# A change to a kernel

A Trainium2 kernel in raw Bass. Each change is traced through the code before it is run; then its result is given, and at the end why.

## The inputs

From the reference program:

~~~python
D_MODEL = 1024
BATCH = 1
SEQ = 2048
DEPTH = 2
DEC_BATCH = 8
DEC_SEQ = 1
PAST_LEN = 8192
PAGE_SIZE = 128
MIX_WIDTH = D_MODEL
A_HEADS = 8
A_HEAD_DIM = MIX_WIDTH // 2 // A_HEADS
A_WIDTH = A_HEADS * A_HEAD_DIM
Q_BLOCK = 128
B_GROUPS = 8
B_WIDTH = MIX_WIDTH - A_WIDTH
B_GROUP_DIM = B_WIDTH // B_GROUPS
B_CHUNK = 128
C_HEADS = 4
C_WIDTH = MIX_WIDTH
C_HEAD_DIM = C_WIDTH // C_HEADS
C_CHUNK = 128
CONV_W = 4
N_ATTN_LAYERS = (DEPTH + 1) // 2
N_MLSTM_LAYERS = DEPTH // 2
EVEN_COLS = 4 * A_WIDTH + A_HEADS + 3 * B_WIDTH
ODD_COLS = 3 * C_WIDTH + 2 * C_HEADS
EPS = 1e-6
kernel_name = "fox_gmlp_mlstm_hybrid_step"
F32 = jnp.float32
~~~

The reference program's inputs, by name, type and shape:

~~~text
x_prompt: float32 [1, 2048, 1024]
x_sample: float32 [8, 1, 1024]
cache_k: float32 [1, 640, 128, 8, 64]
cache_v: float32 [1, 640, 128, 8, 64]
cache_logf: float32 [1, 640, 128, 8]
state_c: float32 [1, 8, 4, 256, 256]
state_n: float32 [1, 8, 4, 256]
state_m: float32 [1, 8, 4]
state_conv: float32 [1, 8, 3, 1024]
page_table: int32 [8, 64]
norm_g: float32 [2, 1024]
final_g: float32 [1024]
even_w_in: float32 [1, 1024, 3592]
even_b_f: float32 [1, 8]
gmlp_ln_g: float32 [1, 512]
gmlp_ln_b: float32 [1, 512]
gmlp_w_s: float32 [1, 8, 128, 128]
gmlp_b_s: float32 [1, 8, 128]
even_w_out: float32 [1, 1024, 1024]
odd_w_in: float32 [1, 1024, 3080]
odd_b_i: float32 [1, 4]
odd_b_f: float32 [1, 4]
conv_w: float32 [1, 4, 1024]
conv_b: float32 [1, 1024]
mlstm_w_q: float32 [1, 4, 256, 256]
mlstm_w_k: float32 [1, 4, 256, 256]
mlstm_w_v: float32 [1, 4, 256, 256]
mlstm_norm_g: float32 [1, 1024]
mlstm_skip: float32 [1, 1024]
odd_w_out: float32 [1, 1024, 1024]
~~~

## The kernel

This version passes the check below. Parts that the changes do not touch are left out, as marked.

~~~python
import concourse.bass as bass
from concourse import mybir
from contextlib import ExitStack
F32 = mybir.dt.float32
BF16 = mybir.dt.bfloat16
I32 = mybir.dt.int32
ALU = mybir.AluOpType
ACT = mybir.ActivationFunctionType
AX = mybir.AxisListType
P = 128
D = 1024
KC = D // P
# ... lines 13 to 17 left out
AH, AD = 8, 64
# ... lines 19 to 37 left out
        self.sem, self.names = sem, names
# ... lines 39 to 42 left out
class Scope:
# ... lines 44 to 51 left out
    def sb(self, name, shape, dt=F32):
        return self.stack.enter_context(self.nc.sbuf_tensor(f"{self.tag}_{name}", shape, dt))
    def ps(self, name, shape=(P, 512), dt=F32):
        return self.stack.enter_context(self.nc.psum_tensor(f"{self.tag}_{name}", list(shape), dt))
    def sem(self, name):
        self.taken.append(self.nc.alloc_semaphore(name=f"{self.tag}_{name}"))
        return self.taken[-1]
    def sems(self, names):
        return {n: self.sem(n) for n in names.split()}
def even_project(nc, io, keep):
    with ExitStack() as stack:
# ... lines 63 to 97 left out
        with ExitStack() as st2:
# ... lines 99 to 101 left out
            const = s2.sem("const")
# ... lines 103 to 127 left out
            def _(pool):
                nc.gpsimd.memset(keep["ident"][:], 0.0).then_inc(const, 1)
                nc.gpsimd.memset(keep["ones"][:], 1.0).then_inc(const, 1)
# ... lines 131 to 160 left out
            def _(act):
# ... lines 162 to 177 left out
                nc.scalar.activation(xT[0][:, :, 0:NB], TR[0][:, 0:KC * NB].rearrange("p (k b) -> p k b", b=NB), ACT.Copy).then_inc(step.sem, 1)
# ... lines 179 to 188 left out
                nc.scalar.activation(v_sb[0:NB, :], part("v"), ACT.Copy).then_inc(step.sem, 1)
# ... lines 190 to 244 left out
        with ExitStack() as st2:
# ... lines 246 to 306 left out
            def _(act):
# ... lines 308 to 315 left out
                def turn_out(t, slot):
                    wait_stage(act, st["turned"], t)
                    wait_stage(act, st["p_v"], t, back=2)
                    for h in range(2):
                        op = nc.scalar.activation(xT[slot][:, 4 * h:4 * h + 4, :], TR[h][:].rearrange("p (g t) -> p g t", g=4), ACT.Copy)
# ... lines 321 to 323 left out
                def body(t, pair, r, last):
                    if not last:
# ... lines 326 to 335 left out
                    nc.scalar.activation(thb[:], BANK["zb"][:], ACT.Tanh, scale=0.5).then_inc(st["a_zb"], 1)
                    wait_stage(act, st["p_za"], t)
                    wait_stage(act, st["gza"], t, back=1)
                    nc.scalar.activation(tha[:], BANK["za"][:], ACT.Tanh, scale=0.5).then_inc(st["a_za"], 1)
                    for n, buf, scale in (("q", q_sb, AD ** -0.5), ("k", k_sb, 1.0), ("v", v_sb, 1.0)):
                        wait_stage(act, st[f"p_{n}"], t)
                        wait_dma(act, out[n], t, back=1)
                        nc.scalar.activation(buf[:], BANK[n][:], ACT.Copy, scale=scale).then_inc(st[f"a_{n}"], 1)
                        wait_stage(act, st[f"a_{n}"], t)
                        act.dma_start(io[f"{n}_prompt"][bass.ds(t * P, P), :], buf[:]).then_inc(out[n], 16)
                    if not last:
# ... lines 347 to 351 left out
            def _(dve):
# ... lines 353 to 366 left out
                def body(t, pair, r, last):
# ... lines 368 to 374 left out
                    def total(g):
# ... lines 376 to 378 left out
                        first = r * 32 + 2 * g
                        dst = keep["scores"][:, bass.ds(pair, 1), :, first:first + 2].rearrange("p a h g -> p (a g) h")
                        op = nc.vector.tensor_reduce(dst, kpage[i][:].rearrange("p j (h d) -> p j h d", h=AH), AX.X, ALU.add)
                        op.then_inc(fr[i], 1)
                    def tile_ops():
                        if not last:
# ... lines 385 to 387 left out
                        if not last:
# ... lines 389 to 430 left out
            def _(pe):
# ... lines 432 to 440 left out
                def body(t, pair, r, last):
# ... lines 442 to 458 left out
                    if not last:
# ... lines 460 to 467 left out
def decode_softmax(nc, io, keep):
    HG = AH * PAGES
    with ExitStack() as st:
        s = Scope(nc, st, "dm")
        rows = s.sb("rows", [P, 4, D])
# ... lines 473 to 487 left out
        rows_in = [s.sem(f"rows{i}") for i in range(4)]
# ... lines 489 to 513 left out
        def _(pool):
            for i in range(4):
                pool.indirect_dma_start(out=rows[:, i, :], out_offset=None, in_=io["cache_logf"],
# ... lines 517 to 523 left out
        def _(act):
# ... lines 525 to 527 left out
            nc.scalar.activation(pz[:], pz[:], ACT.Exp, scale=-1.0)
            nc.scalar.activation(sz[:], sz[:], ACT.Exp, scale=-1.0).then_inc(gate.sem, 1)
            gate.wait(act, "ln")
            nc.scalar.activation(pz[:], pz[:], ACT.Ln, bias=1.0)
            nc.scalar.activation(sz[:], sz[:], ACT.Ln, bias=1.0).then_inc(gate.sem, 1)
            def copy_out(i):
                act.wait_ge(turned, i + 1)
                for h in range(2):
                    dst = lf[:, 2 * i:2 * i + 2, 256 * h:256 * h + 256].rearrange("p b (h g) -> p h b g", h=4)
                    op = nc.scalar.activation(dst, B[2 * i + h][:].rearrange("p (h b g) -> p h b g", h=4, b=2), ACT.Copy)
# ... lines 538 to 540 left out
            nc.scalar.activation(keep["negc"][:].rearrange("p t h -> p h t"), B[7][:, 0:P].rearrange("p (h t) -> p h t", t=NT), ACT.Copy, scale=-1.0).then_inc(gate.sem, 1)
            for i in range(1, 4):
                copy_out(i)
            for i in range(4):
                act.wait_ge(lowered, i + 1)
                nc.scalar.activation(flat(i), flat(i), ACT.Exp).then_inc(exped, 1)
            act.wait_ge(best_step, 3)
            nc.scalar.activation(keep["s_self"][:], keep["s_self"][:], ACT.Exp).then_inc(exped, 1)
        @block.vector
        def _(dve):
# ... lines 551 to 565 left out
            def scan(i):
# ... lines 567 to 571 left out
                nc.vector.tensor_tensor(heads(rows[:, i, :]), l3[:, :, PAGES - 1:PAGES].to_broadcast([P, 2 * AH, PAGES]), l3, ALU.subtract).then_inc(shifted, 1)
# ... lines 573 to 605 left out
        def _(pe):
            def turn(i):
                pe.wait_ge(rows_in[i], 16)
                for h in range(AH):
                    op = nc.tensor.transpose(B[2 * i + h // 4][:, (h % 4) * P:(h % 4 + 1) * P], rows[:, i, h:D:AH], keep["ident"][:])
                op.then_inc(turned, 1)
            def suffix(i):
                pe.wait_ge(copied, i + 1)
                pe.wait_ge(shifted, i + 1)
                for j in range(2):
                    b = 2 * i + j
                    nc.tensor.matmul(B[b][:], keep["after"][:], lf[:, b, :], start=True, stop=False)
                    nc.tensor.matmul(B[b][:], keep["ones"][:], rows[:, i, HG * j:HG * j + HG], start=False, stop=True).then_inc(summed, 1)
            turn(0)
            gate.wait(pe, "cum")
            nc.tensor.matmul(B[6][:, 0:NB * AH], keep["ones"][0:NB, :], each[:].rearrange("p b h -> p (b h)"), start=True, stop=True)
            nc.tensor.matmul(B[7][:, 0:P], keep["upto"][:], plf_h[:].rearrange("p h t -> p (h t)"), start=True, stop=False)
            nc.tensor.matmul(B[7][:, 0:P], keep["ones"][:], pincl[:], start=False, stop=True).then_inc(gate.sem, 1)
# ... lines 624 to 634 left out
            nc.tensor.matmul(B[2][:, 0:NB * AH], keep["ones"][0:NB * AH, :], diag[:], start=True, stop=True).then_inc(peak.sem, 1)
def attend(nc, io, keep):
    with ExitStack() as st:
        s = Scope(nc, st, "at")
        w_out, w_in = keep["w_out"], keep["w_out_in"]
        HP = AH // 2
        GR = SEQ // 512
        UN = GR * HP
        RING = 5
        KT = s.sb("KT", [P, HP, SEQ])
        QT = [s.sb(f"QT{i}", [P, 512]) for i in range(3)]
        V = s.sb("V", [P, NT, AW])
        yA = [s.sb(f"yA{i}", [P, HP, 512]) for i in range(2)]
        yB = s.sb("yB", [P, KC - HP, 512])
        PT = [s.sb(f"PT{i}", [P, 2, 512]) for i in range(3)]
        stage = [s.sb(f"stage{i}", [P, AW]) for i in range(4)]
        xh = [s.sb(f"xh{i}", [P, 512]) for i in range(2)]
        vpage = [s.sb(f"vpage{i}", [P, 2, AW]) for i in range(RING)]
        acc = s.sb("acc", [P, 2, AW])
        rc = s.sb("rc", [P, 512])
        mT = [s.sb(f"mT{i}", [P, 512], BF16) for i in range(2)]
        cT = s.sb("cT", [P, SEQ], BF16)
        cpc = PT[0][:].rearrange("p a n -> p (a n)").bitcast(BF16).rearrange("p (t c) -> p t c", c=P)
# ... lines 658 to 663 stand in the diff
        mpart = s.sb("mpart", [P, 4, 2, GR])
        nm = s.sb("nm", [P, 4, 2])
        pages = s.sb("pages", [NB, PAGES], I32)
        S1 = s.ps("S1", (P, 2, 512))
        S2 = s.ps("S2", (P, 2, 512))
        O, Z, Y, T = (s.ps(n) for n in "OZYT")
        const, c_const = s.sem("const"), s.sem("c_const")
        pages_in = s.sem("pages_in")
        staged = [s.sem(f"staged{i}") for i in range(4)]
        v_in = [s.sem(f"v_in{i}") for i in range(GR)]
        vp_in = [s.sem(f"vp_in{i}") for i in range(RING)]
        x_got = [s.sem(f"x_got{i}") for i in range(2)]
        x_put = [s.sem(f"x_put{i}") for i in range(2)]
# ... lines 677 to 682 stand in the diff
        projected, h_ready = s.sem("projected"), s.sem("h_ready")
        weighed, scaled, added = s.sem("weighed"), s.sem("scaled"), s.sem("added")
        def count(u):
            return 4 * (u // HP + 1)
        first = [0]
        for u in range(UN):
            first.append(first[-1] + count(u))
        STEPS = first[UN]
        TAIL = 8
        unit_of = [u for u in range(UN) for _ in range(count(u))]
        def slot1(n):
            u = unit_of[n]
            qi, b = divmod(n - first[u], u // HP + 1)
            return u, qi, b, 512 if b < u // HP else (qi + 1) * P
        def slot2(i):
            u = unit_of[i]
            j = i - first[u]
            lo = P * max(0, j - 4 * (u // HP))
            return u, j, lo, 512 - lo
        p1_end = []
        for u in range(UN):
            window = count(u) - 1
            for n in range(count(u)):
                ahead = count(u + 1) if u + 1 < UN else 0
                p1_end.append(first[u + 1] + min(ahead, -(-(n + 1) * ahead // window)))
        y_at = [range(0) for _ in range(STEPS + TAIL)]
        for g in range(GR - 1):
            start, room = first[4 * (g + 1)] + 3, 2 * count(4 * (g + 1)) - 3
# ... lines 711 to 713 left out
        for k in range(TAIL):
            y_at[STEPS + k] = range(8 * (GR - 1) + k, 8 * (GR - 1) + k + 1)
        turns = [("k", t, 0) for t in range(4)] + [("c", g, 0) for g in range(GR)] + [("q", u, 0) for u in range(2)] + [("m", 0, 0)]
        t_end = [len(turns)]
        def pe_us(i):
            if i >= STEPS:
                return 7.2
            n = slot2(i)[3]
            p1 = p1_end[i] - (p1_end[i - 1] if i else first[1])
            return (n * 2.1 + n * 3.4) / 1000 + 0.3 + 1.2 * p1 + 7.1 * len(y_at[i])
        spare = [max(0.0, pe_us(i) - (1.2 * (p1_end[i] - (p1_end[i - 1] if i else first[1])) if i < STEPS else 0) - 0.7 * len(y_at[i]))
                 for i in range(STEPS + TAIL)]
        total, so_far, pair_end = sum(spare[:-1]), 0.0, []
        PAIRS = NB * PAGES // 2
        for i in range(STEPS + TAIL):
            so_far += spare[i]
            pair_end.append(min(PAIRS, round(PAIRS * so_far / total)))
        pair_step = [next(i for i in range(STEPS + TAIL) if pair_end[i] > k) for k in range(PAIRS)]
        by_act = [k for k in range(PAIRS) if k % 4 == 2 and pair_step[k] >= 4 and k % 32]
        act_no = {k: n for n, k in enumerate(by_act)}
        dve_no, seen = [], 0
        for k in range(PAIRS):
            dve_no.append(seen)
            seen += k % 32 != 0 and k not in act_no
        scale_at = [[] for _ in range(STEPS + TAIL)]
        at = 0
        for k in by_act:
            for j in range(2):
                at = max(at, pair_step[k] - 2 + j, pair_step[k - RING] + ((k - RING) % 32 == 31))
                assert at <= pair_step[k]
                scale_at[at].append((k, j))
        assert all(pair_step[k + RING] > pair_step[k] for k in range(31, PAIRS - RING, 32))
        done_seq = 0
        for i in range(STEPS + TAIL):
            here = []
            if i < STEPS:
                u, j = slot2(i)[:2]
                g, hp = u // HP, u % HP
                events = [("q", u + 2, 0)] if u + 2 < UN else []
                if hp == 0:
                    events = [("x", 4 * g + t, 0) for t in range(4)] + events
                elif hp < 3 and g + 1 < GR:
# ... lines 756 to 762 stand in the diff
            turns += here
            t_end.append(len(turns))
            if i < STEPS and i + 1 == first[unit_of[i] + 1] and unit_of[i] + 1 < UN:
                turns.append(("m", unit_of[i] + 1, 0))
                t_end[-1] = len(turns)
        while done_seq < NB:
            turns.append(("d", done_seq, 0))
            done_seq += 1
        TE = len(turns)
        d_turn = {a: e for e, (kind, a, _) in enumerate(turns) if kind == "d"}
        m_turn = {a: e for e, (kind, a, _) in enumerate(turns) if kind == "m"}
        x_turn = {(a, h): e for e, (kind, a, h) in enumerate(turns) if kind == "x"}
        q_turn = {a: e for e, (kind, a, _) in enumerate(turns) if kind == "q"}
        k_turn = {a: e for e, (kind, a, _) in enumerate(turns) if kind == "k"}
        loads = [e for e, (kind, _, _) in enumerate(turns) if kind in "kqx"]
        load_no = {e: n for n, e in enumerate(loads)}
# ... lines 779 to 784 left out
        def _(sp):
            sp.dma_start(pages[:], io["page_table"]).then_inc(pages_in, 16)
            def stage_in(n):
                kind, t, half = turns[loads[n]]
                if n >= 4:
                    sp.wait_ge(turned, loads[n - 4] + 1)
                if kind == "q":
                    g, hp = t // HP, t % HP
                    sp.dma_start(stage[n % 4][:].rearrange("p (t c) -> p t c", t=4),
                                 io["q_prompt"][512 * g:512 * g + 512, P * hp:P * hp + P].rearrange("(t p) c -> p t c", p=P)).then_inc(staged[n % 4], 16)
                else:
                    source = {"k": io["k_prompt"], "x": io["mix_scratch"][:, AW * half:AW * half + AW]}[kind]
# ... lines 797 to 813 left out
            for i in range(STEPS + TAIL):
                while got < len(loads) and loads[got] < t_end[min(i + 3, STEPS + TAIL)]:
                    stage_in(got)
                    got += 1
                if i % 8 == 0 and 1 <= i // 8 < GR:
                    values_in(i // 8)
                for k in range(min(PAIRS, (pair_end[i - 1] if i else 0) + RING * (i > 0)), min(PAIRS, pair_end[i] + RING)):
                    page_pair(k)
        @block.gpsimd
# ... lines 823 to 828 stand in the diff
            pool.wait_ge(const, 3)
            n = 3
            for hh in range(2):
                rows = slice(64 * hh, 64 * hh + 64)
                for half in range(2):
                    nc.gpsimd.affine_select(out=m_qk[rows, half, :], in_=m_qk[rows, half, :], compare_op=ALU.is_ge, fill=NEG,
                                            base=-64 * half, pattern=[[1, P]], channel_multiplier=-1).then_inc(const, 1)
                    nc.gpsimd.affine_select(out=m_kq[rows, half, :], in_=m_kq[rows, half, :], compare_op=ALU.is_ge, fill=NEG,
                                            base=64 * half, pattern=[[-1, P]], channel_multiplier=1).then_inc(const, 1)
                    n += 2
                for hp in range(HP):
                    nc.gpsimd.affine_select(out=sel[rows, hp, :], in_=ones_bf[rows, :], compare_op=ALU.is_ge, fill=0.0,
                                            base=-3 * hp, pattern=[[0, P]], channel_multiplier=1).then_inc(const, 1)
                    n += 1
            pool.wait_ge(const, n)
            for hh in range(2):
                rows = slice(64 * hh, 64 * hh + 64)
# ... lines 846 to 851 stand in the diff
                pool.dma_start(xh[y % 2][:], io["x_prompt"][(y // 2) * P:(y // 2 + 1) * P, 512 * (y % 2):512 * (y % 2) + 512]).then_inc(x_got[y % 2], 16)
            residual_in(0)
            residual_in(1)
            for y in range(2 * NT):
                pool.wait_ge(h_ready, y + 1)
                pool.dma_start(io["h1"][(y // 2) * P:(y // 2 + 1) * P, 512 * (y % 2):512 * (y % 2) + 512], xh[y % 2][:]).then_inc(x_put[y % 2], 16)
# ... lines 858 to 861 left out
        @block.scalar
        def _(act):
            def evacuate(e):
                kind, a, half = turns[e]
                act.wait_ge(turned, e + 1)
                if kind == "d":
# ... lines 868 to 873 stand in the diff
                    nc.scalar.activation(cT[:, 512 * a:512 * a + 512], T[:], ACT.Copy).then_inc(evac, 1)
                else:
                    at = slice((a % 4) * P, (a % 4 + 1) * P)
                    if kind == "x" and a // 4 >= 2 - half:
                        act.wait_ge(projected, 8 * (a // 4 - 1 + half))
                    if kind == "k":
                        dst = KT[:, :, a * P:(a + 1) * P]
                    else:
                        dst = yB[:, :, at] if half else yA[(a // 4) % 2][:, :, at]
                    nc.scalar.activation(dst, T[:].rearrange("p (k n) -> p k n", k=4), ACT.Copy).then_inc(evac, 1)
            def exp(i):
                u, j, lo, n = slot2(i)
                act.wait_ge(k_scored, 2 * (i + 1))
                if i >= 3:
                    act.wait_ge(used, 2 * (i - 2))
# ... lines 889 to 901 stand in the diff
                    part = vpage[k % RING][:, j, h * AD:(h + 1) * AD]
                    p = 2 * (k % 32) + j
                    op = nc.scalar.activation(part, part, ACT.Copy, scale=keep["scores"][:, k // 32, h, p:p + 1])
                op.then_inc(scaled, 1)
# ... lines 906 to 919 stand in the diff
                for k, j in scale_at[i]:
                    scale_page(k, j)
            for e in range(t_end[STEPS + TAIL], TE):
                evacuate(e)
        @block.vector
        def _(dve):
            by_pair = lambda ap: ap.rearrange("p t (b a) -> p t a b", a=2)
            c_piece = lambda n: cpc.rearrange("p t (a c) -> p t a c", a=2)[:, :, :, n:3 * HP:3]
# ... lines 928 to 939 left out
            def maximum(n):
                u, qi, b, width = slot1(n)
                dve.wait_ge(q_scored, 2 * (n + 1))
                if n == first[u] and u:
                    dve.wait_ge(lowered, u)
                nc.vector.tensor_reduce(mpart[:, qi, :, b], S1[:, :, 0:width], AX.X, ALU.max).then_inc(maxed, 1)
                if n + 1 == first[u + 1]:
                    limit(u)
            def limit(u):
                g = u // HP
                dve.wait_ge(maxed, first[u + 1])
# ... lines 951 to 965 left out
            def gate(u):
                g, hp = u // HP, u % HP
                rows = yA[g % 2][:, hp, :]
                dve.wait_ge(used, 2 * first[u + 1])
                dve.wait_ge(evac, x_turn[4 * g + 3, 0] + 1)
                nc.vector.scalar_tensor_tensor(rows, O[:], 0.5, rows, ALU.mult, ALU.mult).then_inc(o_free, 1)
            def normalise(u):
                rows = yA[(u // HP) % 2][:, u % HP, :]
                dve.wait_ge(o_free, u + 1)
                dve.wait_ge(inverted, u + 1)
                nc.vector.tensor_tensor(rows, rows, rc[:], ALU.mult).then_inc(gated, 1)
            def page_pair(k):
                b = k // 32
                w = keep["scores"][:, b, :, 2 * (k % 32):2 * (k % 32) + 2].rearrange("p h j -> p j h").unsqueeze(3).to_broadcast([P, 2, AH, AD])
                split = lambda ap: ap.rearrange("p j (h d) -> p j h d", h=AH)
                here = vpage[k % RING][:]
                dve.wait_ge(vp_in[k % RING], 32 * (k // RING + 1))
                if k % 32 == 0:
                    if b:
                        dve.wait_ge(added, k)
                    nc.vector.tensor_tensor(split(acc[:]), split(here), w, ALU.mult).then_inc(added, 1)
                else:
                    if k in act_no:
                        dve.wait_ge(scaled, 2 * (act_no[k] + 1))
                    else:
                        nc.vector.tensor_tensor(split(here), split(here), w, ALU.mult).then_inc(weighed, 1)
                        dve.wait_ge(weighed, dve_no[k] + 1)
                    dve.wait_ge(added, k)
                    nc.vector.tensor_tensor(here if k % 32 == 31 else acc[:], acc[:], here, ALU.add).then_inc(added, 1)
# ... lines 995 to 998 left out
            for n in range(first[1]):
                maximum(n)
            for i in range(STEPS + TAIL):
                if i < STEPS:
                    todo = list(range(p1_end[i - 1] if i else first[1], p1_end[i]))
                    for n in todo[:1]:
# ... lines 1005 to 1012 stand in the diff
                    gate(UN - 1)
                    normalise(UN - 1)
                for k in range(pair_end[i - 1] if i else 0, pair_end[i]):
                    page_pair(k)
                for y in y_at[i]:
                    residual(y)
        @block.tensor
        def _(pe):
            halves = (slice(0, 64), slice(64, 128))
            def turn(e):
                kind, a, half = turns[e]
                if e:
                    pe.wait_ge(evac, e)
                if kind == "d":
                    pe.wait_ge(added, 32 * (a + 1))
# ... lines 1028 to 1033 stand in the diff
                        op = nc.tensor.matmul(T[:, t * P:(t + 1) * P], pc[:, t, :], keep["ident_bf"][:], start=True, stop=True)
                elif kind == "c":
                    pe.wait_ge(c_split, 5)
                    for t in range(4):
                        op = nc.tensor.matmul(T[:, t * P:(t + 1) * P], cpc[:, 4 * a + t, :], keep["ident_bf"][:], start=True, stop=True)
                else:
                    n = load_no[e]
                    pe.wait_ge(staged[n % 4], 16 * (n // 4 + 1))
                    for c in range(4):
                        op = nc.tensor.transpose(T[:, c * P:(c + 1) * P], stage[n % 4][:, c * P:(c + 1) * P], keep["ident"][:])
                op.then_inc(turned, 1)
            def score_queries(n):
                u, qi, b, width = slot1(n)
                g, hp = u // HP, u % HP
                if n == first[u]:
                    pe.wait_ge(evac, max(q_turn[u], k_turn[4 * g + 3]) + 1)
# ... lines 1050 to 1053 left out
                for hh, rows in enumerate(halves):
                    nc.tensor.matmul(S1[:, hh, 0:width], QT[u % 3][rows, qi * P:(qi + 1) * P], KT[rows, hp, 512 * b:512 * b + width],
                                     start=True, stop=False, skip_group_check=True)
                for hh, rows in enumerate(halves):
                    op = nc.tensor.matmul(S1[:, hh, 0:width], sel[rows, hp, :], cT[rows, 512 * b:512 * b + width],
                                          start=False, stop=True, skip_group_check=True)
                    if b < g:
                        op.then_inc(q_scored, 1)
                if b == g:
                    for half in range(2):
                        for hh, rows in enumerate(halves):
                            op = nc.tensor.matmul(S1[:, hh, qi * P + 64 * half:qi * P + 64 * half + 64], m_qk[rows, half, :],
                                                  keep["ident_bf"][rows, 64 * hh:64 * hh + 64], start=False, stop=True, skip_group_check=True)
                            if half == 1:
                                op.then_inc(q_scored, 1)
            def score_keys(i):
                u, j, lo, n = slot2(i)
                g, hp = u // HP, u % HP
                if i:
                    pe.wait_ge(exped, 2 * i)
                for hh, rows in enumerate(halves):
                    nc.tensor.matmul(S2[:, hh, 0:n], KT[rows, hp, j * P:(j + 1) * P], QT[u % 3][rows, lo:512],
                                     start=True, stop=False, skip_group_check=True)
                if j >= 4 * g:
                    for half in range(2):
                        for hh, rows in enumerate(halves):
                            nc.tensor.matmul(S2[:, hh, 64 * half:64 * half + 64], m_kq[rows, half, :],
                                             keep["ident_bf"][rows, 64 * hh:64 * hh + 64], start=False, stop=False, skip_group_check=True)
                if j == 0:
                    pe.wait_ge(evac, m_turn[u] + 1)
                for hh, rows in enumerate(halves):
                    nc.tensor.matmul(S2[:, hh, 0:n], ones_bf[rows, :], mT[u % 2][rows, lo:512],
                                     start=False, stop=True, skip_group_check=True).then_inc(k_scored, 1)
            def product(i):
                u, j, lo, n = slot2(i)
# ... lines 1089 to 1095 stand in the diff
                last = j == count(u) - 1
# ... lines 1097 to 1105 stand in the diff
                if y == 0:
                    pe.wait_ge(w_in, 16 * KC)
                if y % 8 == 0:
                    pe.wait_ge(gated, HP * (g + 1))
                    pe.wait_ge(evac, x_turn[4 * g + 3, 1] + 1)
                    if g == GR - 1:
                        pe.wait_ge(exped, 2 * STEPS)
                        pe.wait_ge(maxed, STEPS)
# ... lines 1114 to 1116 left out
                for k in range(KC):
                    op = nc.tensor.matmul(y_bank(y), (yA[g % 2] if k < HP else yB)[:, k % HP, (t % 4) * P:(t % 4 + 1) * P], w_out[:, k, 512 * m:512 * m + 512], start=k == 0, stop=k == KC - 1)
# ... lines 1119 to 1121 left out
            for n in range(first[1]):
                score_queries(n)
            turn(t_end[0] - 1)
            for i in range(STEPS):
                score_keys(i)
                todo = list(range(p1_end[i - 1] if i else first[1], p1_end[i]))
                for n in todo[:1]:
                    score_queries(n)
                here = list(range(t_end[i], t_end[i + 1]))
                for e in here:
# ... lines 1132 to 1139 left out
                for e in here:
                    if turns[e][0] == "m":
                        turn(e)
            product(STEPS - 1)
            for i in range(STEPS, STEPS + TAIL):
# ... lines 1145 to 1148 left out
            for e in range(t_end[STEPS + TAIL], TE):
                turn(e)
        main.close()
        with ExitStack() as st2:
# ... lines 1153 to 1155 left out
            picked = rc[0:NB, 64:64 + NB * AH].rearrange("p (b h) -> p b h", b=NB)
            total = rc[0:NB, 192:192 + AH]
            attT = rc[:, 0:4 * NB].rearrange("p (c b) -> p c b", b=NB)
            rows, xs, vs, own = yA[0][0:NB, 0:2, :].rearrange("p a n -> p (a n)"), yA[1][0:NB, 0:2, :].rearrange("p a n -> p (a n)"), stage[0][0:NB, :], stage[1][0:NB, :]
            sT = PT[0][:, 0, 0:KC * NB].rearrange("p (k b) -> p k b", b=NB)
# ... lines 1161 to 1163 left out
            def _(sp):
                sp.dma_start(rows, io["s_mixed"]).then_inc(load, 16)
# ... lines 1166 to 1171 left out
            def _(act):
                step.wait(act, "yT")
                nc.scalar.activation(sT, Y[:, 0:KC * NB].rearrange("p (k b) -> p k b", b=NB), ACT.Copy).then_inc(step.sem, 1)
            @block.vector
            def _(dve):
                nc.vector.tensor_copy(attT, keep["s_dec"][:, 0:4 * NB].rearrange("p (b c) -> p c b", c=4)).then_inc(step.sem, 1)
                step.wait(dve, "pick")
                nc.vector.tensor_tensor(picked, Z[0:NB, 0:NB * AH].rearrange("p (b h) -> p b h", b=NB),
# ... lines 1180 to 1188 left out
                nc.vector.tensor_tensor(v3(own), v3(vs), keep["s_self"][:].unsqueeze(2).to_broadcast([NB, AH, AD]), ALU.mult).then_inc(step.sem, 1)
                step.wait(dve, "add_v")
                nc.vector.tensor_tensor(own, own, T[0:NB, :], ALU.add).then_inc(step.sem, 1)
                step.wait(dve, "norm")
                nc.vector.tensor_tensor(v3(own), v3(own), total.unsqueeze(2).to_broadcast([NB, AH, AD]), ALU.mult).then_inc(step.sem, 1)
                step.wait(dve, "gate")
                nc.vector.scalar_tensor_tensor(rows[:, 0:AW], own, 0.5, rows[:, 0:AW], ALU.mult, ALU.mult).then_inc(step.sem, 1)
# ... lines 1196 to 1198 left out
            def _(pe):
                step.wait(pe, "turn")
                nc.tensor.matmul(Z[0:NB, 0:NB * AH], keep["ones"][:, 0:NB], keep["w_sum"][:], start=True, stop=True)
                for c in range(4):
                    op = nc.tensor.transpose(T[0:NB, c * P:(c + 1) * P], attT[:, c, :], keep["ident"][:])
                op.then_inc(step.sem, 1)
                step.wait(pe, "turn_y")
                for k in range(KC):
                    op = nc.tensor.transpose(Y[:, k * NB:(k + 1) * NB], rows[:, k * P:(k + 1) * P], keep["ident"][0:NB, 0:NB])
# ... lines 1208 to 1213 left out
def mlstm(nc, io, keep):
    with ExitStack() as st:
# ... lines 1216 to 1228 left out
        with ExitStack() as st2:
# ... lines 1230 to 1274 left out
            def tiles(eng, body):
                body(0, first=True)
                with eng.Fori(1, NT - 1) as t:
                    body(t)
                body(NT - 1, last=True)
# ... lines 1280 to 1283 left out
            def _(sp):
# ... lines 1285 to 1291 left out
                for sem, lo, hi in ((w_first, 0, CW), (w_z, CW, 2 * CW), (w_o, 2 * CW, 3 * CW)):
                    for k in range(KC):
                        sp.dma_start(w[:, k, lo:hi], io["odd_w_in"][k * P:(k + 1) * P, lo:hi]).then_inc(sem, 16)
                sp.dma_start(wv[:], io["w_v"].rearrange("h (c p) e -> p h c e", p=P)).then_inc(w_v, 16)
                def body(t, first=False, last=False):
                    if not last:
# ... lines 1298 to 1313 left out
            def _(pool):
# ... lines 1315 to 1333 left out
                def body(t, first=False, last=False):
                    if not last:
# ... lines 1336 to 1341 left out
            def _(act):
# ... lines 1343 to 1356 left out
                def turn_out(t):
                    wait_stage(act, q["p_xT"], t)
                    wait_stage(act, q["p_o"], t, back=1)
                    for m in range(2):
                        op = nc.scalar.activation(xT[:, 4 * m:4 * m + 4, :], B[4 + m][:].rearrange("p (k n) -> p k n", k=4), ACT.Copy)
# ... lines 1362 to 1365 left out
                for j, dst in enumerate((wqT, wkT)):
                    for h in range(CH):
                        op = nc.scalar.activation(dst[h // 2][:, h % 2, :, :], B[4 * j + h][:].rearrange("p (e d) -> p e d", e=2), ACT.Copy)
                op.then_inc(wT_copied, 1)
                act.wait_ge(g_made, 1)
                for h in range(CH):
                    op = nc.scalar.activation(G[:, h, :, :], B[h][:].rearrange("p (c d) -> p c d", c=2), ACT.Copy)
# ... lines 1373 to 1375 left out
                def body(t, first=False, last=False):
# ... lines 1377 to 1381 left out
                    nc.scalar.activation(e4[:], e4[:], ACT.Exp, scale=-1.0).then_inc(q["a_e"], 1)
                    wait_stage(act, q["a_e"], t)
                    nc.scalar.activation(e4[:], e4[:], ACT.Ln, bias=1.0).then_inc(q["a_ln"], 1)
# ... lines 1385 to 1387 left out
                    if first:
                        act.wait_ge(const, 1)
                    for m in range(2):
                        op = nc.scalar.activation(xcT[:, 4 * m:4 * m + 4, 3:P + 3], k4(B[m][:]), ACT.Copy)
# ... lines 1392 to 1394 left out
                    for c in range(KC):
                        op = nc.scalar.activation(cv[:, c, :], xcT[:, c, 3:P + 3], ACT.Identity, bias=cb[:, c:c + 1], scale=cw[:, c, 3:4])
                    op.then_inc(q["a_cv0"], 1)
                    if not last:
                        square(t + 1)
                    wait_stage(act, q["d_cv2"], t)
                    nc.scalar.activation(th[:], cv[:], ACT.Tanh, scale=0.5).then_inc(q["a_th"], 1)
                    wait_stage(act, q["p_z"], t)
                    wait_dma(act, y_stored, t, back=1)
                    for m in range(2):
                        op = nc.scalar.activation(sz[:, 512 * m:512 * m + 512], B[6 + m][:], ACT.Tanh, scale=0.5)
# ... lines 1406 to 1408 left out
                    for m in range(2):
                        op = nc.scalar.activation(tho[:, 512 * m:512 * m + 512], B[m][:], ACT.Tanh, scale=0.5)
# ... lines 1411 to 1413 left out
                    for m in range(2):
                        op = nc.scalar.activation(va[:, 2 * m:2 * m + 2, 0:CD], B[4 + m][:].rearrange("p (h v) -> p h v", h=2), ACT.Copy)
# ... lines 1416 to 1419 left out
                    for h in range(CH):
                        op = nc.scalar.activation(wt[:, h, :], B[3][:, h * P:(h + 1) * P], ACT.Exp, bias=gg[:, h:h + 1], scale=-1.0)
                    op.then_inc(q["a_w"], 1)
                    wait_stage(act, q["d_dd"], t)
                    nc.scalar.activation(dd[:], dd[:], ACT.Exp).then_inc(q["a_dd"], 1)
                    wait_stage(act, q["p_u"], t)
                    wait_stage(act, q["p_inter"], t, back=1, per_tile=4)
                    for m in range(2):
                        op = nc.scalar.activation(uT[:, 4 * m:4 * m + 4, :], k4(B[6 + m][:]), ACT.Copy, scale=0.5 * CD ** -0.5)
# ... lines 1429 to 1432 left out
                    for h in range(CH):
                        op = nc.scalar.activation(kw[:, h * CD:(h + 1) * CD], B[h // 2][:, (h % 2) * CD:(h % 2 + 1) * CD], ACT.Identity, scale=wlh[:, h:h + 1])
                    op.then_inc(q["a_kw"], 1)
                    if not last:
                        turn_out(t + 1)
                    for h in range(CH):
                        wait_stage(act, q["p_inter"], t, per_tile=4, nth=h + 1)
                        wait_stage(act, q["d_num"], t, back=1, per_tile=4)
                        nc.scalar.activation(inter[:, h, :], B[INTER[h]][:, 0:A1], ACT.Identity, scale=dd[:, h:h + 1]).then_inc(q["a_inter"], 1)
# ... lines 1442 to 1552 left out
            def _(pe):
# ... lines 1554 to 1577 left out
                def body(t, first=False, last=False):
# ... lines 1579 to 1601 left out
                    nc.tensor.matmul(B[2][:, 12:16], keep["ones"][:], lf[:], start=True, stop=True)
                    nc.tensor.matmul(B[2][0:CH, 16:17], lf[:], keep["ones"][:, 0:1], start=True, stop=True).then_inc(q["p_cum"], 1)
# ... lines 1604 to 1667 left out
        with ExitStack() as st2:
# ... lines 1669 to 1760 left out
            def _(act):
# ... lines 1762 to 1764 left out
                nc.scalar.activation(xT[:], B[0][:, 0:KC * NB].rearrange("p (k b) -> p k b", b=NB), ACT.Copy).then_inc(step.sem, 1)
# ... lines 1766 to 1774 left out
                nc.scalar.activation(e4[:], e4[:], ACT.Exp, scale=-1.0).then_inc(step.sem, 1)
                step.wait(act, "ln")
                nc.scalar.activation(e4[:], e4[:], ACT.Ln, bias=1.0).then_inc(step.sem, 1)
                step.wait(act, "edd")
                nc.scalar.activation(dd[:], dd[:], ACT.Exp).then_inc(step.sem, 1)
                step.wait(act, "cth")
                nc.scalar.activation(th, acc[:], ACT.Tanh, scale=0.5).then_inc(step.sem, 1)
                step.wait(act, "cT")
                nc.scalar.activation(cT[:], B[0][:, 0:KC * NB].rearrange("p (k b) -> p k b", b=NB), ACT.Copy, scale=0.5)
                nc.scalar.activation(xcT[:], B[0][:, KC * NB:2 * KC * NB].rearrange("p (k b) -> p k b", b=NB), ACT.Copy).then_inc(step.sem, 1)
# ... lines 1785 to 1889 left out
            def _(pe):
# ... lines 1891 to 1921 left out
                nc.tensor.matmul(B[7][:, 0:NB * CH], keep["ones"][0:NB, :], ad[:].rearrange("p b h -> p (b h)"), start=True, stop=True).then_inc(step.sem, 1)
# ... lines 1923 to 1940 left out
def finish(nc, io, keep, w, w_in):
    LAST = NT
    with ExitStack() as st:
# ... lines 1944 to 1950 left out
        T = [s.ps(f"T{i}") for i in range(4)]
        O = [s.ps(f"O{i}") for i in range(4)]
# ... lines 1953 to 2103 left out
        keep = {
            "ident": g.sb("ident", [P, P]), "ones": g.sb("ones", [P, P]),
            "upto": g.sb("upto", [P, P]), "after": g.sb("after", [P, P]),
            "mask_bf": g.sb("mask_bf", [P, P], BF16), "maskT_bf": g.sb("maskT_bf", [P, P], BF16),
            "ident_bf": g.sb("ident_bf", [P, P], BF16), "minus_half": g.sb("minus_half", [P, 1]),
            "half": g.sb("half", [P, 1]),
# ... lines 2110 to 2147 left out
~~~

## The check

Each version is built for the chip and then run in the instruction-level simulator with its race detector on. The run must end, and the outputs must be finite and agree with the reference within bounds. A version can fail by a data race, a semaphore race, a deadlock, NaN or inf, wrong values, a read of memory that it has not written, or a refusal by the build. The simulator fills memory that was never written with NaN and refuses most reads of bytes that still belong to an earlier tile.

## Change 1, to the kernel above

~~~diff
--- before.py
+++ after.py
@@ -658,6 +658,7 @@
         pc = s.sb("pc", [P, 4, P], BF16)
         sel = s.sb("sel", [P, HP, P], BF16)
         ones_bf = s.sb("ones_bf", [P, P], BF16)
+        join = [s.sb(f"join{i}", [P, P]) for i in range(2)]
         m_qk = s.sb("m_qk", [P, 2, P], BF16)
         m_kq = s.sb("m_kq", [P, 2, P], BF16)
         cres = s.sb("cres", [P, NT, 2, HP])
@@ -677,6 +678,7 @@
         q_scored, maxed = s.sem("q_scored"), s.sem("maxed")
         lowered, limited = s.sem("lowered"), s.sem("limited")
         c_split, w_summed = s.sem("c_split"), s.sem("w_summed")
+        joined = s.sem("joined")
         k_scored, exped, used = s.sem("k_scored"), s.sem("exped"), s.sem("used")
         turned, evac = s.sem("turned"), s.sem("evac")
         o_free, z_free, inverted, gated = s.sem("o_free"), s.sem("z_free"), s.sem("inverted"), s.sem("gated")
@@ -756,7 +758,11 @@
                     events = [("k", 4 * g + 2 + 2 * hp + t, 0) for t in range(2)] + events
                 if hp >= 2:
                     events = events + [("x", 4 * g + 2 * hp - 4 + t, 1) for t in range(2)]
+                if j == 1 and u:
+                    here.append(("z", u - 1, 0))
                 here += events[j * len(events) // count(u):(j + 1) * len(events) // count(u)]
+            elif i == STEPS:
+                here.append(("z", UN - 1, 0))
             while done_seq < NB and i and pair_end[i - 1] >= 32 * (done_seq + 1):
                 here.append(("d", done_seq, 0))
                 done_seq += 1
@@ -823,6 +829,8 @@
         def _(pool):
             nc.gpsimd.memset(cpc, 0.0).then_inc(c_const, 1)
             nc.gpsimd.memset(pc[:], 0.0).then_inc(c_const, 1)
+            for i in range(2):
+                nc.gpsimd.memset(join[i][:], 0.0).then_inc(joined, 1)
             nc.gpsimd.memset(ones_bf[:], 1.0).then_inc(const, 1)
             nc.gpsimd.memset(m_qk[:], 0.0).then_inc(const, 1)
             nc.gpsimd.memset(m_kq[:], 0.0).then_inc(const, 1)
@@ -846,6 +854,14 @@
                 for hp in range(HP):
                     nc.gpsimd.affine_select(out=sel[rows, hp, :], in_=sel[rows, hp, :], compare_op=ALU.is_ge, fill=0.0,
                                             base=3 * hp + 2, pattern=[[0, P]], channel_multiplier=-1).then_inc(const, 1)
+            pool.wait_ge(const, 3 + 8 + 16)
+            n = 2
+            for i in range(2):
+                for strip in range(2 + 2 * i):
+                    hh = strip % 2
+                    pool.wait_ge(joined, n)
+                    n += 1
+                    nc.gpsimd.memset(join[i][32 * strip:32 * strip + 1, 64 * hh:64 * hh + 64], 1.0).then_inc(joined, 1)
             def residual_in(y):
                 if y >= 2:
                     pool.wait_ge(x_put[y % 2], 16 * (y // 2))
@@ -868,6 +884,10 @@
                     nc.scalar.activation(keep["s_dec"][:, 4 * a:4 * a + 4], T[:, 0:4], ACT.Copy).then_inc(evac, 1)
                 elif kind == "m":
                     nc.scalar.activation(mT[a % 2][:], T[:], ACT.Copy).then_inc(evac, 1)
+                elif kind == "z":
+                    nc.scalar.activation(rc[:], T[:], ACT.Ln).then_inc(evac, 1)
+                    act.wait_ge(evac, e + 1)
+                    nc.scalar.activation(rc[:], rc[:], ACT.Exp, scale=-1.0).then_inc(inverted, 1)
                 elif kind == "q":
                     nc.scalar.activation(QT[a % 3][:], T[:], ACT.Copy).then_inc(evac, 1)
                 elif kind == "c":
@@ -889,13 +909,12 @@
                 for hh in range(2):
                     h = 2 * (u % HP) + hh
                     nc.scalar.activation(PT[i % 3][:, hh, 0:n], S2[:, hh, 0:n], ACT.Exp, bias=keep["negc"][:, j, h:h + 1]).then_inc(exped, 1)
-            def invert(u):
+            def sums_out(u):
                 act.wait_ge(used, 2 * first[u + 1])
                 if u:
                     act.wait_ge(gated, u)
-                nc.scalar.activation(rc[:], Z[:], ACT.Ln).then_inc(z_free, 1)
-                act.wait_ge(z_free, u + 1)
-                nc.scalar.activation(rc[:], rc[:], ACT.Exp, scale=-1.0).then_inc(inverted, 1)
+                strips = slice(0, P) if u >= HP else slice(0, 64)
+                nc.scalar.activation(rc[strips, :], Z[strips, :], ACT.Copy).then_inc(z_free, 1)
             def scale_page(k, j):
                 act.wait_ge(vp_in[k % RING], 32 * (k // RING + 1))
                 for h in range(AH):
@@ -906,14 +925,14 @@
             for e in range(t_end[0]):
                 evacuate(e)
             for i in range(STEPS):
-                if i > 1 and i - 1 == first[unit_of[i - 1]]:
-                    invert(unit_of[i - 1] - 1)
                 exp(i)
+                if i and i == first[unit_of[i]]:
+                    sums_out(unit_of[i] - 1)
                 for e in range(t_end[i], t_end[i + 1]):
                     evacuate(e)
                 for k, j in scale_at[i]:
                     scale_page(k, j)
-            invert(UN - 1)
+            sums_out(UN - 1)
             for i in range(STEPS, STEPS + TAIL):
                 for e in range(t_end[i], t_end[i + 1]):
                     evacuate(e)
@@ -1005,8 +1024,8 @@
                         maximum(n)
                     if i and i == first[unit_of[i]]:
                         gate(unit_of[i] - 1)
-                    if i > 1 and i - 1 == first[unit_of[i - 1]]:
-                        normalise(unit_of[i - 1] - 1)
+                    if i > 2 and i - 2 == first[unit_of[i - 2]]:
+                        normalise(unit_of[i - 2] - 1)
                     for n in todo[1:]:
                         maximum(n)
                 elif i == STEPS:
@@ -1028,6 +1047,13 @@
                     for c in range(4):
                         for j in range(2):
                             op = nc.tensor.matmul(T[:, c:c + 1], vpage[(32 * a + 31) % RING][:, j, c * P:(c + 1) * P], keep["ones"][:, 0:1], start=j == 0, stop=j == 1, skip_group_check=True)
+                elif kind == "z":
+                    pe.wait_ge(z_free, a + 1)
+                    pe.wait_ge(joined, 8)
+                    if a < HP:
+                        op = nc.tensor.matmul(T[:], join[0][0:64, :], rc[0:64, :], start=True, stop=True)
+                    else:
+                        op = nc.tensor.matmul(T[:], join[1][:], rc[:], start=True, stop=True)
                 elif kind == "m":
                     pe.wait_ge(limited, 5 * (a + 1))
                     for t in range(4):
@@ -1089,7 +1115,6 @@
                 hp = u % HP
                 if j == 0 and u:
                     pe.wait_ge(o_free, u)
-                    pe.wait_ge(z_free, u)
                 if j % 4 == 0 and u % HP == 0:
                     pe.wait_ge(v_in[j // 4], 16)
                 pe.wait_ge(exped, 2 * (i + 1))
@@ -1097,9 +1122,21 @@
                 for hh, rows in enumerate(halves):
                     h = 2 * hp + hh
                     nc.tensor.matmul(O[rows, lo:512], V[:, j, h * AD:(h + 1) * AD], PT[i % 3][:, hh, 0:n], start=j == 0, stop=last, skip_group_check=True)
-                for hh, rows in enumerate(halves):
-                    nc.tensor.matmul(Z[rows, lo:512], keep["ones"][:, 0:AD], PT[i % 3][:, hh, 0:n], start=j == 0, stop=last,
-                                     skip_group_check=True).then_inc(used, 1)
+                if u < HP:
+                    if j == 0 and u:
+                        pe.wait_ge(z_free, u)
+                    for hh in range(2):
+                        nc.tensor.matmul(Z[32 * hh:32 * hh + 32, lo:512], keep["ones"][:, 0:32], PT[i % 3][:, hh, 0:n], start=j == 0, stop=last,
+                                         skip_group_check=True).then_inc(used, 1)
+                elif j % 2:
+                    if j == 1:
+                        pe.wait_ge(z_free, u)
+                    for odd in range(2):
+                        at, width = slot2(i - 1 + odd)[2:]
+                        for hh in range(2):
+                            strip = 32 * (2 * odd + hh)
+                            nc.tensor.matmul(Z[strip:strip + 32, at:512], keep["ones"][:, 0:32], PT[(i - 1 + odd) % 3][:, hh, 0:width], start=j == 1,
+                                             stop=last, skip_group_check=True).then_inc(used, 1)
             def project(y):
                 t, m = y // 2, y % 2
                 g = t // 4
~~~

### Trace

1. Hunks in order.
 - SBUF: `join`, two [128,128] fp32 tensors, 1024 bytes per partition.
 - Semaphore `joined`.
 - Turn list: kind "z", at `j == 1` of unit u for u-1, and at `i == STEPS` for the last unit.
 - Pool: zero fill of `join`, then six one-row memsets to 1.0.
 - ACT `evacuate`: "z" does Ln from bank T into `rc`, then Exp in place.
 - ACT: `invert` becomes `sums_out`, Z to `rc`, at `i == first[unit_of[i]]` after `exp(i)`.
 - DVE: `normalise` moves to the unit's end plus 2.
 - PE `turn`: "z" multiplies `join` by `rc` into T.
 - PE `product`: the `z_free` wait moves. Z gets 32-row strips, two for u < 4; for u >= 4 four, written only at odd j.

2. Space, in bytes per partition. KT 32768, QT 6144, V 32768, yA 16384, yB 8192, PT 12288, stage 8192, xh 4096, vpage 20480, acc 4096, rc 2048, mT 2048, cT 4096 give 153600. pc 1024, sel 1024, ones_bf 256, m_qk 512, m_kq 512, cres 512, mpart 128, nm 32, pages 256 bring 157856; `join` makes 158880. From `keep`, by use: w_out 32768, scores 16384, the printed constants about 2824, negc 512, and s_self, s_dec and w_sum about 416. The sum is about 211784, against 208 KiB = 212992, which the Trainium skill's SBUF page gives as the approximate usable size. About 1.2 KB remains. Part of `keep` is left out, so this is a small open risk, not a finding.

3. Does `joined` count right? Zero fills give 2. The loops run 2 and 4 strips, each waiting n = 2..7 and adding one, so the end is 8, and PE waits 8. The `const` wait is 3 + 8 + 16 = 27: three memsets, eight selects on m_qk/m_kq, eight plus eight on sel. That matches. Row starts 0, 32, 64, 96 with one partition are ordinary SBUF operands. Only Pool increments `joined`. Closed.

4. Is the sum right? For u < 4, strip hh lies at Z rows 32hh. `join[0]` has ones at row 0 for columns 0-63 and row 32 for columns 64-127, so T rows 0-63 get head 0's sum and 64-127 head 1's. For u >= 4, strip = 2*odd + hh, and `hh = strip % 2` in the memset agrees; rows 0 and 64 add for head 0, 32 and 96 for head 1. All 32 rows of a strip are equal, and only one is picked. Closed by those rows.

5. Is every Z column started? For u >= 4, g >= 1, so steps j = 0 and 1 have lo = 0 and width 512: `start=j == 1` covers each strip fully. For u < 4, j = 0 has lo = 0. Counts are 4, 8, 12, 16, so the final j is odd and no even step is left over. Strips are separate 32-partition quadrants, and the Trainium skill's PSUM page makes accumulation groups in different quadrants of one bank independent, so a `start` does not clear another strip's bits. M = 32 at 0/32/64/96 fits the column-tile rule. Unwritten rows: for u < 4 the copy and matmul take rows 0:64 only, both strips written. Closed.

6. Can PT be overwritten while an even step's sum is still due? `exp(i)` waits `used >= 2*(i-2)`. Take u = 4, first[4] = 16: step 16 adds none, step 17 adds four, taking `used` from 32 to 36. exp(19) reuses PT[1] of step 16 and waits 34, reached after the two `odd = 0` matmuls, which read PT[16 % 3]. exp(20) waits 36, after those reading PT[2]. Matmuls finish in program order by the TensorE page, so the O reads are covered too. Does it hang? product(17) waits exped 36, given by exp(17). By the final `product(STEPS - 1)`, product lags one iteration, and product(17) precedes score_keys(19). Closed.

7. Chain over a unit boundary, u = 0, first[1] = 4. ACT: exp(4), then sums_out(0) waits used 8 (product(3), PE iteration 4). At iteration 5 the z turn waits z_free 1; ACT evacuates after exp(5). The Ln waits `turned`, so PE has finished reading `rc`; `act.wait_ge(evac, e + 1)` orders the Exp after the Ln. DVE normalise(0) comes at iteration 6 on `inverted` 1. The next sums_out waits `gated` u before overwriting `rc`. Z is not restarted before `z_free` u, at j = 0 or j = 1 respectively. Closed.

8. Evacuations of iteration first[u] now follow sums_out, which needs product(first[u]-1). Could PE sit on a second turn before that product? A block needs two non-m turns in that iteration. At j = 0 the slice gives `len(events) // count(u)`: for u = 2 it is 5//4 = 1; for u = 1 and 3, 3//4 = 0; for g >= 1, at most 5//8 = 0. A "d" would have to join at i = 8, needing 32 of 256 pairs done after about 8 of 168 steps, which the time-proportional spread does not give. One turn waits only for evacuations of earlier iterations. Closed by the slice.

9. Projection: y_at begins at first[4(g+1)] + 3, while normalise of unit 4g+3 runs at +2 and its z turn at +1. PE need not pass its own project to release that. x evacuations wait on `projected` from earlier groups. Turn indices (`loads`, `x_turn`, `m_turn`) are all recomputed, and `kind in "kqx"` leaves z out. `m` is at the unit's last step and z at j = 1, so PE's late handling of `m` does not cross z. Closed.

10. Tail: project(24) waits gated 16, which needs z turn 15 in the STEPS range. ACT does sums_out(15), then evacuates; DVE gates and normalises. Does PE turn before it projects at i = STEPS? Those four lines are left out. The reverse order would hang. In the main loop the `for e in here:` opens before the gap holding product, and the same order in the tail would suffice. This remains open.

11. Weighing. No printed line shows a fault. The riskiest new access is the delayed read of PT by the even step's sums, closed by `used >= 2*(i-2)` meeting the first two of four increments. The residual risks are the unseen tail order (deadlock) and about 1 KB of space. The forecast is a pass.

Verdict before the run: it passes the check (chance of passing: 75 in 100).

### Result

The version passed the check. It also gave the right result on a Trainium2 chip.

## Why change 1 passed

A near version failed with a data race:

~~~text
RaceCondition: Serialization hazard (Pool instruction with Q7 core 2 writing SBUF partitions 32-47 then Pool instruction with Q7 core 0 writing SBUF partitions 32-47): the earlier instruction is Pool instruction #90 and engine Pool is only synchronized with Pool instructions through #86 when the current instruction issues; two Q7 cores both reading, or both writing, the same 16 SBUF partitions at the same time can corrupt data and hang the Pool engine (seen on trn2 hardware). Make the Pool engine wait for the earlier instruction's completion before it issues the current one.
Earlier instruction:
[cut]
~~~

From that version to this one:

~~~diff
--- before.py
+++ after.py
@@ -855,8 +855,11 @@
                     nc.gpsimd.affine_select(out=sel[rows, hp, :], in_=sel[rows, hp, :], compare_op=ALU.is_ge, fill=0.0,
                                             base=3 * hp + 2, pattern=[[0, P]], channel_multiplier=-1).then_inc(const, 1)
-            pool.wait_ge(joined, 2)
+            pool.wait_ge(const, 3 + 8 + 16)
+            n = 2
             for i in range(2):
                 for strip in range(2 + 2 * i):
                     hh = strip % 2
+                    pool.wait_ge(joined, n)
+                    n += 1
                     nc.gpsimd.memset(join[i][32 * strip:32 * strip + 1, 64 * hh:64 * hh + 64], 1.0).then_inc(joined, 1)
             def residual_in(y):
~~~

The easiest place to break was Pool's last `affine_select` block, followed by the new one-row memsets. The rule comes from the message: two Q7 cores must not both write the same 16 SBUF partitions unless the first has completed. The GPSIMD page agrees that consecutive Pool instructions are no barrier between cores, but its example is a stale read. Cores are counted from an operand's start partition. A select on `sel[rows, hp, :]` with rows 0-63 therefore uses core 2 for partitions 32-47, while a memset starting at `32 * strip` = 32 uses core 0 for them.

The tensors differ, so no data dependence asks for a wait. `pool.wait_ge(const, 3 + 8 + 16)` is enough to order the two, since all 27 `const` increments, the final eight selects included, come before it. The near version had `pool.wait_ge(joined, 2)` there, which covers only the zero fills. Its message names core 2, then core 0, on partitions 32-47, with Pool synchronized only through #86. #90 is likely the fourth of the rows 0-63 selects, and the later instruction likely the strip 1 memset of `join[0]`. The per-strip `joined` waits came in the same edit. Each memset touches one partition, so core 0 does all six. With those waits the strip 1 memset also waits for the strip 0 memset, which is issued after the selects, so the pair of runs shows that a completion wait was missing but does not tell which of the added waits alone would suffice.

The trace in hindsight. The forecast was right. Steps 4 to 7 carry the pass: the strip sums, the column starts, the `PT` reuse (`used` at 34 and 36) and the boundary chain hold when recounted. Step 3 recounts 3 + 8 + 16 correctly but treats it as semaphore arithmetic, calls the row starts "ordinary SBUF operands", and never asks which Q7 cores the selects and memsets use. The hazard that broke the near version was thus unexamined, and step 11 named the `PT` read as riskiest instead. Step 2 rested partly on unseen `keep` entries, step 8 on an unrecounted page-pair spread and step 10 on the left-out tail. The pass settles the space and the tail order, and no deadlock arose.

To carry over. When a Pool compute instruction is added with a different start partition from its neighbours on that engine, work out which Q7 core touches each 16-partition block, counting from the start. Where two cores meet on a block, look for a completion wait between them, even if the tensors differ.
